# A change to a kernel

A Trainium2 kernel in Tile. Each change is traced through the code before it is run; then its result is given, and at the end why.

## The inputs

From the reference program:

~~~python
D_MODEL = 1024
BATCH = 1
SEQ = 256
DEPTH = 2
DEC_BATCH = 1
DEC_SEQ = 1024
PAST_LEN = 256
GRID_W = 64
N_HEADS = 8
N_KV = 2
HEAD_DIM = 64
GQA_G = N_HEADS // N_KV
ATT_W = N_HEADS * HEAD_DIM
KV_W = N_KV * HEAD_DIM
WINDOW = 128
BLOCK = 128
ROPE_BASE = 10000.0
LRU_W = 512
LRU_BLOCKS = 8
LRU_BD = LRU_W // LRU_BLOCKS
LRU_CONV = 4
LRU_C = 8.0
FNET_GROUPS = 4
FNET_W = 512
FNET_GD = FNET_W // FNET_GROUPS
HY_W = 512
HY_ORDER = 2
HY_CONV = 3
HY_BANDS = 16
HY_EMB = 1 + 2 * HY_BANDS
HY_HID = 64
HY_FILT = 2 * HY_ORDER * HY_W
HY_DECAY_MIN = math.log(100.0) / 1.5
HY_DECAY_MAX = math.log(100.0) / 0.3
EVEN_IN = ATT_W + 2 * KV_W + 2 * LRU_W
EVEN_OUT = ATT_W + LRU_W
ODD_IN = FNET_W + (HY_ORDER + 1) * HY_W
ODD_OUT = FNET_W + HY_W
D_FF = 4 * D_MODEL
N_MOD = 6
N_EVEN = (DEPTH + 1) // 2
N_ODD = DEPTH // 2
EPS = 1e-6
NEG = -1e30
kernel_name = 'hybrid_diffusion_prefix_step'
~~~

The reference program's inputs, by name, type and shape:

~~~text
x_prompt: float32 [1, 256, 1024]
x_sample: float32 [1, 1024, 1024]
c: float32 [1, 1024]
cache_k: float32 [1, 1, 256, 2, 64]
cache_v: float32 [1, 1, 256, 2, 64]
state_lru: float32 [1, 1, 2, 512]
c_ctx: float32 [1024]
mod_w: float32 [2, 1024, 6144]
mod_b: float32 [2, 6144]
norm_mix: float32 [2, 1024]
norm_mlp: float32 [2, 1024]
norm_final: float32 [1024]
mlp_w1: float32 [2, 1024, 4096]
mlp_w2: float32 [2, 4096, 1024]
ev_w_in: float32 [1, 1024, 1792]
ev_w_out: float32 [1, 1024, 1024]
attn_sink: float32 [1, 8]
lru_conv_w: float32 [1, 4, 512]
lru_conv_b: float32 [1, 512]
lru_w_r: float32 [1, 2, 8, 64, 64]
lru_b_r: float32 [1, 2, 512]
lru_w_i: float32 [1, 2, 8, 64, 64]
lru_b_i: float32 [1, 2, 512]
lru_lambda: float32 [1, 2, 512]
od_w_in: float32 [1, 1024, 2048]
od_w_out: float32 [1, 1024, 1024]
hy_conv_w: float32 [1, 3, 1536]
hy_conv_b: float32 [1, 1536]
hy_w1: float32 [1, 33, 64]
hy_b1: float32 [1, 64]
hy_w2: float32 [1, 64, 64]
hy_b2: float32 [1, 64]
hy_w3: float32 [1, 64, 2048]
hy_freq: float32 [1, 2, 64]
hy_log_decay: float32 [1, 2048]
hy_bias: float32 [1, 2, 512]
~~~

## The kernel

This version passes the check below. Parts that the changes do not touch are left out, as marked.

~~~python
import contextlib
import math
import numpy as np
import concourse.bass as bass
from concourse import mybir
F32 = mybir.dt.float32
F32R = mybir.dt.float32r
AF = mybir.ActivationFunctionType
ALU = mybir.AluOpType
AX = mybir.AxisListType
PSUM = bass.MemoryType.PSUM
DRAM = bass.MemoryType.DRAM
D = 1024
LP = 256
LS = 1024
NT = LP + LS
KD = D // 128
CH = [(0, 256, 0), (256, 512, 1), (768, 512, 1)]
HC = [(0, 258), (258, 512), (770, 512)]
HW = 1282
SLOTS = 32
EPS = 1e-6
RC = math.sqrt(0.5)
MAGIC = 12582912.0
TWO_PI = 2.0 * math.pi
C1 = 6.28125
C2 = TWO_PI - C1
FWD = {0: 0, 4: 1, 1: 2, 2: 5, 3: 8}
INV = {0: 11, 4: 13, 1: 15, 2: 18, 3: 21}
NBLK = 24
def _hi(a):
    u = np.ascontiguousarray(a, dtype=np.float32).view(np.uint32).astype(np.uint64)
    u = (u + 0x7FF + ((u >> 12) & 1)) & 0xFFFFF000
    return u.astype(np.uint32).view(np.float32)
def _split(a):
    h = _hi(a.astype(np.float32))
    l = _hi((a - h.astype(np.float64)).astype(np.float32))
    return h, l
# ... lines 39 to 41 left out
    def ph(f0):
        return 2 * np.pi * b[:, None] * (f0 + 8 * f[None, :]) / 2048.0
# ... lines 44 to 73 left out
def _const_arrays():
# ... lines 75 to 79 left out
    for L in (LS, LP):
# ... lines 81 to 85 left out
    for L in (LS, LP):
# ... lines 87 to 91 left out
        zs.append(np.concatenate([tn[:, None], np.cos(a), -np.sin(a)], axis=1).T)
    c["zt"] = np.concatenate([zs[0], zs[1], zs[0][:, ::-1], zs[1][:, ::-1]], axis=1).astype(np.float32)
    tn = np.zeros((128, 2, 10))
    for d in range(2):
        for tt in range(10):
            L, t0 = (LS, tt * 128) if tt < 8 else (LP, (tt - 8) * 128)
            t = t0 + np.arange(128)
            if d:
                t = L - 1 - t
            tn[:, d, tt] = -(t.astype(np.float32) / np.float32(L))
    c["ntn"] = tn.astype(np.float32)
    pos = np.arange(LS)
    row, col = (pos // 64).astype(np.float32), (pos % 64).astype(np.float32)
    inv = (np.float32(10000.0) ** (-np.arange(16, dtype=np.float32) / np.float32(16))).astype(np.float32)
    cs, sn = np.zeros((64, LS)), np.zeros((64, LS))
    for a, pp in enumerate((row, col)):
        ang = (pp[:, None] * inv[None, :]).astype(np.float32).astype(np.float64)
        for hlf in range(2):
            sl = slice(a * 32 + hlf * 16, a * 32 + hlf * 16 + 16)
            cs[sl] = np.cos(ang).T
            sn[sl] = np.sin(ang).T * (1 if hlf else -1)
    c["rope"] = np.stack([np.tile(cs, (2, 1)), np.tile(sn, (2, 1))], axis=1).astype(np.float32)
    j, q = np.meshgrid(np.arange(128), np.arange(128))
# ... lines 115 to 125 left out
def _pack(i):
    def A(x):
        return np.asarray(x)
# ... lines 129 to 138 left out
    def tiles(w):
        K, M = w.shape
        return w.reshape(K // 128, 128, M // 128, 128).transpose(2, 1, 0, 3).reshape(M // 128, 128, K)
# ... lines 142 to 159 left out
    def cht(v):
        return v.reshape(v.shape[:-1] + (v.shape[-1] // 128, 128))
    sm = []
    cw = cht(A(i["lru_conv_w"])[0])
    sm.append(cw.transpose(2, 1, 0).reshape(128, 16))
    sm.append(cht(A(i["lru_conv_b"])[0]).T)
    for n in ("lru_b_r", "lru_b_i", "lru_lambda", "state_lru"):
        sm.append(cht(A(i[n]).reshape(2, 512)).transpose(2, 1, 0).reshape(128, 8))
    o["lrus"] = np.concatenate(sm, axis=1)
    g = np.zeros((4, 128, 2, 2, 128), np.float32)
    for t, n in enumerate(("lru_w_r", "lru_w_i")):
        w = A(i[n])[0]
        for j in range(4):
# ... lines 173 to 177 left out
    o["hys"] = np.concatenate([hw.reshape(128, 36), hb], axis=1)
    o["hw1"] = A(i["hy_w1"])[0]
    w2 = A(i["hy_w2"])[0]
    bd = np.zeros((128, 128), np.float32)
    bd[:64, :64] = w2
    bd[64:, 64:] = w2
    o["hw2"] = bd
    w3 = A(i["hy_w3"])[0]
    o["hw3"] = np.concatenate([w3, w3], axis=0).reshape(128, 2, 2, 512)
    v = np.stack([A(i["hy_b1"])[0], A(i["hy_freq"])[0, 0], A(i["hy_b2"])[0], A(i["hy_freq"])[0, 1]], axis=1)
    o["hv"] = np.concatenate([v, v], axis=0)
    o["hld"] = A(i["hy_log_decay"]).reshape(1, 2, 2, 512)
    o["hbias"] = cht(A(i["hy_bias"])[0]).transpose(2, 0, 1).reshape(128, 8)
    return {k: np.ascontiguousarray(v, dtype=np.float32) for k, v in o.items()}
def f(ap):
    return ap.bitcast(F32)
def build(tc, a, out, dbg=None):
    nc = tc.nc
    V, S, G, T = nc.vector, nc.scalar, nc.gpsimd, nc.tensor
    ld = nc.sync.dma_start
    dbg = dbg or {}
    root = contextlib.ExitStack()
    cp = root.enter_context(tc.tile_pool(name="cp", bufs=1))
    tp = root.enter_context(tc.tile_pool(name="tp", bufs=4))
    wp = root.enter_context(tc.tile_pool(name="wp", bufs=2))
    gp = root.enter_context(tc.tile_pool(name="gp", bufs=SLOTS))
    dp = root.enter_context(tc.tile_pool(name="dp", bufs=1, space=DRAM))
    psum = {}
    def open_banks():
        st = contextlib.ExitStack()
        psum["b"] = st.enter_context(tc.tile_pool(name="pb", bufs=6, space=PSUM))
        psum["t"] = st.enter_context(tc.tile_pool(name="pt", bufs=2, space=PSUM))
        psum["st"] = st
    def slot(name, shape, dt=F32):
        return gp.tile(shape, dt, tag="g", name=name)
    def tmp(name, shape=(128, 512)):
        return tp.tile(list(shape), F32, tag="t", name=name)
    def bank():
        return psum["b"].tile([128, 512], F32, tag="b", name="pb")
    def tbank():
        return psum["t"].tile([128, 512], F32, tag="t", name="pt")
    def const(name, shape):
        t = cp.tile(shape, F32, name="c_" + name)
        ld(t, a[name])
        return t
    ident = const("ident", [128, 128])
    sel = const("sel", [128, 2])
    cc = const("cc", [128, 8, 2])
    mb = const("mb", [128, 2, 48])
    gn = const("gn", [128, 5, 8])
    ones = cp.tile([128, 128], F32, name="ones")
    G.memset(ones, 1.0)
    kscr = dp.tile([2, 5, 2, 128, 1024], F32, name="kscr")
    kscp = dp.tile([2, 2, 2, 128, 512], F32, name="kscp")
    xscr = dp.tile([8, 128, NT], F32, name="xscr")
    cscr = dp.tile([2, 1024], F32, name="cscr")
    qscr = dp.tile([4, 128, NT], F32, name="qscr")
    lscr = dp.tile([2, 2, 128, 1283], F32, name="lscr")
    yscr = dp.tile([8, 128, NT], F32, name="yscr")
    fscr = dp.tile([128, 10, 512], F32, name="fscr")
    x1scr = dp.tile([128, 10, 512], F32, name="x1scr")
    x2scr = dp.tile([4, 128, NT], F32, name="x2scr")
    def sub(eng, o, x, y):
        eng.tensor_tensor(o, x, y, ALU.subtract)
    def split(src, hi, lo, eng=None):
        S.copy(hi, src)
        sub(eng or V, lo, src, f(hi))
    def mm3(ps, seq):
        n = len(seq) * 3
        i = 0
        for (wh, wl), (mh, ml) in seq:
            for w, m in ((wh, mh), (wh, ml), (wl, mh)):
                T.matmul(ps, w, m, start=(i == 0), stop=(i == n - 1))
                i += 1
    st = slot("silu", [128, 8, 32])
    mod = [[cp.tile([128, 8, 2], F32, name=f"mod{l}{i}") for i in range(6)] for l in range(2)]
    macc = cp.tile([128, 6, 2, 8, 2], F32, name="macc")
    sg = cp.tile([128, 8, 2], F32, name="sg")
# ... lines 256 to 265 left out
    def modulation_pe(i):
        mss = []
        for jj in range(2):
            ps = tbank()
            for h in range(2):
                for kk in range(2):
                    w = wp.tile([128, 4, 256], F32, tag="wr", name="mw")
                    ld(w.rearrange("p k c -> p (k c)"), a["mw"][4 * i + 2 * jj + h, kk])
                    for g in range(4):
                        T.matmul(ps[32 * g:32 * g + 32, 256 * h:256 * h + 256], st[:, 4 * kk + g, :], w[:, g, :],
                                 start=(kk == 0), stop=(kk == 1))
            ms = tmp("ms")
            S.copy(ms, ps)
            mss.append(ms)
        p2 = tbank()
        for c in range(8):
            T.matmul(p2[:, 2 * c:2 * c + 2], mss[c // 4][:, 128 * (c % 4):128 * (c % 4) + 128], sel, start=True, stop=True)
        V.tensor_tensor(mod[0][i], p2[:, 0:16].rearrange("p (c s) -> p c s", s=2),
                        mb[:, 0, 8 * i:8 * i + 8].unsqueeze(2).to_broadcast([128, 8, 2]), ALU.add)
    def modulation(l, which):
        for hf in range(2):
            cb = cp.tile([128, 2, 512], F32, tag="cb", name="cb")
            for s_ in range(2):
                ld(cb[:, s_], cscr[s_:s_ + 1, 512 * hf:512 * hf + 512].to_broadcast([128, 512]))
            for i in which:
                for c2 in range(4):
                    w = wp.tile([128, 2, 512], F32, tag="wr", name="mt")
                    ld(w.rearrange("p c k -> p (c k)"), a["mt"][l, i, hf, c2])
                    for c in range(2):
                        j = tmp("mj")
                        for s_ in range(2):
                            V.scalar_tensor_tensor(j if s_ == 0 else w[:, c], w[:, c], 1.0, cb[:, s_], ALU.mult, ALU.mult,
                                                   accum_out=macc[:, i, hf, 2 * c2 + c, s_:s_ + 1])
                    yield
        for i in which:
            m = mod[l][i]
            V.tensor_tensor(m, macc[:, i, 0], macc[:, i, 1], ALU.add)
            V.tensor_tensor(m, m, mb[:, l, 8 * i:8 * i + 8].unsqueeze(2).to_broadcast([128, 8, 2]), ALU.add)
        yield
    def drain(g):
        for _ in g:
            pass
    def pull(g, n=1):
        for _ in range(n):
            next(g, None)
    def mkcoef(name, l, sc, gi):
        t = cp.tile([128, 8, 2], F32, name=name)
        V.tensor_scalar(t, mod[l][sc], 1.0, None, ALU.add)
        V.tensor_tensor(t, t, gn[:, gi].unsqueeze(2).to_broadcast([128, 8, 2]), ALU.mult)
        return t
    def load_tab(cls, inv, where):
        t0 = (INV if inv else FWD)[cls]
        nb = (2 if inv else 1) if cls in (0, 4) else 3
        r = []
        for i in range(nb):
            if where == "g":
                t = slot("tab", [128, 2, 512], F32R)
            else:
                tag = ("wr", "wh", "wl")[i]
                t = wp.tile([128, 2, 512], F32R, tag=tag, name="tab")
            G.dma_start(t, a["dft"][:, t0 + i])
            r.append(t)
        return r
    def sp2(src, name, eng=None):
        hi, lo = slot(name + "h", [128, 2, 512], F32R), slot(name + "l", [128, 2, 512], F32R)
        split(src, hi, lo, eng)
        return hi, lo
    def fwd_mm(ps, cls, tab, Ar, Ai, ri, m):
        seq = []
        for kt in range(2):
            def tb(blk, c0):
                return tab[blk][:, 0, kt * 256 + c0:kt * 256 + c0 + 128], tab[blk][:, 1, kt * 256 + c0:kt * 256 + c0 + 128]
            ar = (Ar[0][:, kt, :], Ar[1][:, kt, :])
            if cls in (0, 4):
                seq.append((tb(0, 128 * ri), ar))
            else:
                ai = (Ai[0][:, kt, :], Ai[1][:, kt, :])
                if ri == 0:
                    seq += [(tb(0, 128 * m), ar), (tb(1, 128 * m), ai)]
                else:
                    seq += [(tb(0, 128 * m), ai), (tb(2, 128 * m), ar)]
        mm3(ps, seq)
    def s4(name):
        return slot(name, [128, 2, 512])
    rcol = cp.tile([128, 2, 2, 4], F32, name="rcol")
    hbias = const("hbias", [128, 8])
    def hidden():
        sm = slot("fsm", [128, 216])
        hw2, hv, ntn, hw1 = sm[:, 0:128], sm[:, 128:132], sm[:, 132:152], sm[0:33, 152:216]
        zt = [slot(f"zt{d}", [33, NT]) for d in range(2)]
        ld(hw1, a["hw1"])
        ld(hv, a["hv"])
        for d in range(2):
            ld(zt[d], a["zt"][:, NT * d:NT * d + NT])
        ld(hw2, a["hw2"])
        ld(ntn, a["ntn"].rearrange("p d t -> p (d t)"))
        hid = None
        for lay in range(2):
            t1 = slot("sa", [128, NT])
            new = slot(f"hid{lay}", [128, NT])
            for c0, n in ((0, 512), (512, 512), (1024, 256)):
                ps = bank()
                if lay == 0:
                    for d in range(2):
                        T.matmul(ps[64 * d:64 * d + 64, 0:n], hw1, zt[d][:, c0:c0 + n], start=True, stop=True)
                else:
                    T.matmul(ps[:, 0:n], hw2, hid[:, c0:c0 + n], start=True, stop=True)
                t = t1[:, c0:c0 + n]
                V.tensor_scalar(t, ps[:, 0:n], hv[:, 2 * lay:2 * lay + 1], hv[:, 2 * lay + 1:2 * lay + 2], ALU.add, ALU.mult)
                k = slot("sn", [128, 2, 512])
                k1, k2 = k[:, 0, 0:n], k[:, 1, 0:n]
                G.tensor_scalar(k2, t, 1.0 / TWO_PI, MAGIC, ALU.mult, ALU.add)
                G.tensor_scalar(k1, k2, MAGIC, -C1, ALU.subtract, ALU.mult)
                G.tensor_scalar(k2, k2, MAGIC, -C2, ALU.subtract, ALU.mult)
                V.tensor_tensor(t, t, k1, ALU.add)
                V.tensor_tensor(t, t, k2, ALU.add)
                G.tensor_scalar(t, t, 3.1415925, -3.1415925, ALU.min, ALU.max)
                S.activation(new[:, c0:c0 + n], t, AF.Sin)
            hid = new
        hst = []
        for d in range(2):
            own, oth = slice(64 * d, 64 * d + 64), slice(64 - 64 * d, 128 - 64 * d)
            t = slot(f"hst{d}", [128, NT], F32R)
            S.copy(t[own], hid[own])
            sub(V, t[oth], hid[own], f(t[own]))
            hst.append(t)
        return hst, ntn
    class Filt:
        pass
    def filt_begin(n):
        o = Filt()
        o.n, o.E, o.O = n, {}, {}
        o.ed = s4("ed")
        ld(o.ed, a["hld"][:, :, n].to_broadcast([128, 2, 512]))
        S.activation(o.ed, o.ed, AF.Exp)
        r = s4("w3r")
        ld(r, a["hw3"][:, :, n])
        o.w3 = sp2(r, "w3")
        return o
    def filt_gen(o, q, hst, ntn):
        e, od = s4("E"), s4("O")
        o.E[q], o.O[q] = e, od
        for b in range(2):
            tt = (2 * q + b + 8) % 10
            w = s4("win")
            for d in range(2):
                S.activation(w[:, d], o.ed[:, d], AF.Exp, scale=ntn[:, 10 * d + tt:10 * d + tt + 1])
                ps = bank()
                for i in range(2):
                    T.matmul(ps, hst[d][:, tt * 128:tt * 128 + 128], o.w3[i][:, d], start=(i == 0), stop=(i == 1))
                V.tensor_tensor(w[:, d], ps, w[:, d], ALU.mult)
            G.tensor_tensor(e[:, b], w[:, 0], w[:, 1], ALU.add)
            (G if b and q % 2 else V).tensor_tensor(od[:, b], w[:, 0], w[:, 1], ALU.subtract)
    def filt_stats(o):
        n = o.n
        ps = tbank()
        for L in (1, 0):
            acc = [None, None]
            for q in ([0] if L else [1, 2, 3, 4]):
                for i, src in enumerate((o.E[q], o.O[q])):
                    sq = s4("fsq")
                    S.activation(sq, src, AF.Square)
                    if acc[i] is None:
                        acc[i] = sq
                    else:
                        (G if i else V).tensor_tensor(acc[i], acc[i], sq, ALU.add)
            for c in range(4):
                for x in range(4):
                    T.matmul(ps[:, 4 * L + c:4 * L + c + 1], acc[x // 2][:, x % 2, 128 * c:128 * c + 128], ones[:, 0:1],
                             start=(x == 0), stop=(x == 3))
        w = tp.tile([128, 4, 8], F32, tag="fv", name="fv", bufs=1)
        v, r, t, bn = [w[:, i] for i in range(4)]
        V.tensor_scalar(v, ps[:, 0:8], 0.5, EPS, ALU.mult, ALU.add)
        S.activation(t, v, AF.Sqrt)
        V.reciprocal(r, t)
        V.tensor_tensor(t, r, r, ALU.mult)
        V.tensor_tensor(t, t, v, ALU.mult)
        V.tensor_scalar(t, t, -0.5, 1.5, ALU.mult, ALU.add)
        V.tensor_tensor(r, r, t, ALU.mult)
        V.tensor_tensor(bn, v, r, ALU.mult)
        V.tensor_tensor(bn.rearrange("p (l c) -> p l c", c=4), bn.rearrange("p (l c) -> p l c", c=4),
                        hbias[:, 4 * n:4 * n + 4].unsqueeze(1).to_broadcast([128, 2, 4]), ALU.mult)
        V.tensor_copy(rcol[:, n, 0], r[:, 0:4])
        V.tensor_scalar(rcol[:, n, 1], r[:, 4:8], 4.0, None, ALU.mult)
        pr = tbank()
        T.transpose(pr[0:8, 0:128], bn, ident)
        br = tmp("brow", (8, 128))
        V.tensor_copy(br, pr[0:8, 0:128])
        row = slot("brow", [1, 1024])
        ld(row, br)
        for L in (1, 0):
            q = 0 if L else 1
            for x in (o.E[q], o.O[q]):
                V.tensor_tensor(x[0:1, 0], x[0:1, 0], row[:, 512 * L:512 * L + 512], ALU.add)
    def filt_out(dst, cls, tab, Ar, Ai, nr):
        for ri in range(2):
            kt = slot("kt", [128, nr, 512])
            for m in range(nr):
                ps = bank()
                fwd_mm(ps, cls, tab, Ar, Ai, ri, m)
                S.copy(kt[:, m, :], ps)
            ld(dst[ri], kt.rearrange("p a b -> p (a b)"))
    def filt_pre(o, odd):
        if not odd:
            x = [o.E[q] for q in range(1, 5)]
            t0, t1 = s4("t0"), s4("t1")
            G.tensor_tensor(t0, x[0], x[2], ALU.add)
            V.tensor_tensor(t1, x[1], x[3], ALU.add)
            V.tensor_tensor(x[0], x[0], x[2], ALU.subtract)
            G.tensor_tensor(x[3], x[3], x[1], ALU.subtract)
            V.tensor_tensor(x[2], t0, t1, ALU.add)
            V.tensor_tensor(t0, t0, t1, ALU.subtract)
            o.inp = {0: (x[2], None), 4: (t0, None), 2: (x[0], x[3])}
        else:
            x = [o.O[q] for q in range(1, 5)]
            t0, t1 = s4("t0"), s4("t1")
            G.tensor_tensor(t0, x[3], x[1], ALU.subtract)
            V.tensor_tensor(t1, x[1], x[3], ALU.add)
            V.scalar_tensor_tensor(x[1], t0, -RC, x[0], ALU.mult, ALU.add)
            V.scalar_tensor_tensor(x[3], t1, -RC, x[2], ALU.mult, ALU.subtract)
            V.scalar_tensor_tensor(t0, t0, RC, x[0], ALU.mult, ALU.add)
            V.scalar_tensor_tensor(t1, t1, -RC, x[2], ALU.mult, ALU.add)
            o.inp = {1: (x[1], x[3]), 3: (t0, t1)}
    def filt_cls(o, cls):
        tab = load_tab(cls, False, "w")
        r, i = o.inp[cls]
        Ar = sp2(r, "ar")
        Ai = sp2(i, "ai", G) if i is not None else None
        nr = 1 if cls in (0, 4) else 2
        filt_out(kscr[o.n, cls, :, :, 0:512 * nr], cls, tab, Ar, Ai, nr)
        if cls in (0, 4):
            Ap = sp2((o.O if cls else o.E)[0], "ap")
            filt_out(kscp[o.n, cls // 4], cls, tab, Ap, None, 1)
    class Norm:
        pass
    def norm_begin(coef, shift):
        s = Norm()
        s.coef, s.shift, s.acc, s.k, s.h = coef, shift, None, 0, []
        return s
    def norm_tile(s, k, x, defer=False):
        sq = slot("nsq", [128, NT])
        S.activation(sq, x, AF.Square)
        if s.acc is None:
            s.acc = sq
        else:
            G.tensor_tensor(s.acc, s.acc, sq, ALU.add)
        s.x = getattr(s, "x", []) + [x]
        if s.coef is not None and not defer:
            norm_h(s, k)
    def norm_h(s, k):
        x = s.x[k]
        hi, lo = slot(f"hh{k}", [128, HW], F32R), slot(f"hl{k}", [128, HW], F32R)
        for si, (c0, d0, n) in enumerate(((0, 0, 256), (256, 258, 1024))):
            S.activation(hi[:, d0:d0 + n], x[:, c0:c0 + n], AF.Copy, scale=s.coef[:, k, si:si + 1])
            V.scalar_tensor_tensor(lo[:, d0:d0 + n], x[:, c0:c0 + n], s.coef[:, k, si:si + 1], f(hi[:, d0:d0 + n]), ALU.mult, ALU.subtract)
        split(s.shift[:, k, :], hi[:, 256:258], lo[:, 256:258])
        s.h.append((hi, lo))
    def norm_end(s):
        ps = tbank()
        for t in range(10):
            T.matmul(ps[:, t:t + 1], s.acc[:, 128 * t:128 * t + 128], ones[:, 0:1], start=True, stop=True)
        w = tp.tile([128, 3, 10], F32, tag="nv", name="nv", bufs=2)
        v, r, q = w[:, 0], w[:, 1], w[:, 2]
        V.tensor_scalar(v, ps[:, 0:10], 1.0 / D, EPS, ALU.mult, ALU.add)
        S.activation(r, v, AF.Sqrt)
        V.reciprocal(r, r)
        V.tensor_tensor(q, r, r, ALU.mult)
        V.tensor_tensor(q, q, v, ALU.mult)
        V.tensor_scalar(q, q, -0.5, 1.5, ALU.mult, ALU.add)
        V.tensor_tensor(r, r, q, ALU.mult)
        R = cp.tile([128, NT], F32, tag="R", name="R")
        for c0, N, _ in CH:
            nt, t0 = N // 128, c0 // 128
            dg = tmp("dg", (128, 4, 128))[:, 0:nt]
            V.tensor_tensor(dg, ident.unsqueeze(1).to_broadcast([128, nt, 128]),
                            r[:, t0:t0 + nt].unsqueeze(2).to_broadcast([128, nt, 128]), ALU.mult)
            p2 = tbank()
            T.matmul(p2[:, 0:N], ones, dg.rearrange("p a b -> p (a b)"), start=True, stop=True)
            S.copy(R[:, c0:c0 + N], p2[:, 0:N])
        return R
    def wload(src, n=1024):
        raw = wp.tile([128, 1024], F32, tag="wr", name="wr")[:, 0:n]
        ld(raw, src)
        hi = wp.tile([128, 1024], F32R, tag="wh", name="wh")[:, 0:n]
        lo = wp.tile([128, 1024], F32R, tag="wl", name="wl")[:, 0:n]
        split(raw, hi, lo)
        return hi, lo
    def proj(w, wofs, wstride, hs, cols, nk=8, order=None):
        ps = [bank() for _ in cols]
        order = order or range(nk)
        for ki, k in enumerate(order):
            sl = slice(wofs + wstride * k, wofs + wstride * k + 128)
            for pi, (wi, hi) in enumerate(((0, 0), (0, 1), (1, 0))):
                for c, (c0, N) in enumerate(cols):
                    T.matmul(ps[c][:, 0:N], w[wi][:, sl], hs[k][hi][:, c0:c0 + N],
                             start=(ki == 0 and pi == 0), stop=(ki == nk - 1 and pi == 2))
        return ps
    NC = [(c0, N) for c0, N, _ in CH]
    def bvec(ps):
        b = tp.tile([128, 2], F32, tag="bv", name="bv", bufs=4)
        S.copy(b, ps[0][:, 256:258])
        return b
    def evac(ps, R, dst, bias=True):
        b = bvec(ps)
        for c, (c0, N, s) in enumerate(CH):
            V.tensor_tensor(dst(c0, N), ps[c][:, 0:N], R[:, c0:c0 + N], ALU.mult)
        S.activation(dst(0, 256), dst(0, 256), AF.Identity, bias=b[:, 0:1])
        S.activation(dst(256, 1024), dst(256, 1024), AF.Identity, bias=b[:, 1:2])
    def update(ps, gate, m, xold, xnew):
        for c, (c0, N, s) in enumerate(CH):
            V.scalar_tensor_tensor(xnew[:, c0:c0 + N], ps[c][:, 0:N], gate[:, m, s:s + 1],
                                   xold[:, c0:c0 + N], ALU.mult, ALU.add)
    def mlp(l, xt, s, filler, nxt):
        R = norm_end(s)
        for fc in range(8):
            us = []
            for q in range(4):
                w = wload(a["w1"][l, 4 * fc + q])
                ps = proj(w, 0, 128, s.h, HC)
                pull(filler, 3 if fc == 0 else 1)
                uh = slot("uh", [128, NT], F32R)
                ul = slot("ul", [128, NT], F32R)
                b = bvec(ps)
                for c, (c0, N, si) in enumerate(CH):
                    t = tmp("ut")[:, 0:N]
                    V.tensor_tensor(t, ps[c][:, 0:N], R[:, c0:c0 + N], ALU.mult)
                    S.activation(t, t, AF.Relu, bias=b[:, si:si + 1])
                    G.tensor_tensor(t, t, t, ALU.mult)
                    split(t, uh[:, c0:c0 + N], ul[:, c0:c0 + N])
                us.append((uh, ul))
            for cpair in range(4):
                w = wload(a["w2"][l, fc, cpair])
                for c2 in range(2):
# ... lines 599 to 601 left out
                    if fc == 7:
                        norm_tile(nxt, m, xt[m])
                pull(filler)
        drain(filler)
    def even_in(s, R, filler):
        hs = s.h
        segs = ((2, 0, 256), (261, 256, 1024))
        W2 = 1286
        ws = cp.tile([128, 52], F32, name="lrus")
        ld(ws, a["lrus"])
        cw = ws[:, 0:16].rearrange("p (j k) -> p j k", k=4)
        cb = ws[:, 16:20]
        br = ws[:, 20:28].rearrange("p (j d) -> p j d", d=2)
        bi = ws[:, 28:36].rearrange("p (j d) -> p j d", d=2)
        lam = ws[:, 36:44]
        h0 = ws[:, 44:52].rearrange("p (j d) -> p j d", d=2)
        sm = cp.tile([128, 6, 8], F32, name="lsm")
        e, sg_, s2, ac, sp, nsp = [sm[:, i] for i in range(6)]
        V.tensor_scalar(ac, lam, -1.0, None, ALU.mult)
        V.tensor_tensor(e, lam, ac, ALU.max)
        S.activation(e, e, AF.Exp, scale=-1.0)
        V.tensor_scalar(sg_, e, 2.0, None, ALU.add)
        V.reciprocal(sg_, sg_)
# ... lines 625 to 640 left out
        lst = cp.tile([128, 2, 4], F32, name="lst")
# ... lines 642 to 644 left out
        FW = slice(2, 1285)
        def T5(n):
            return slot(n, [128, W2])
        def pc(c0):
            return 2 + c0 if c0 == 0 else 5 + c0
        def pads(t):
            for z0, zn in ((0, 2), (258, 3), (1285, 1)):
                G.memset(t[:, z0:z0 + zn], 0.0)
# ... lines 653 to 730 left out
        def roped(t):
            for s0 in (0, 512):
                c0 = 256 + s0
                q = t[:, c0:c0 + 512]
                r1, r2 = tmp("r1"), tmp("r2")
                V.stream_shuffle(r1, q, smask)
                G.tensor_tensor(r1, r1, rope[1][:, s0:s0 + 512], ALU.mult)
                V.tensor_tensor(r2, q, rope[0][:, s0:s0 + 512], ALU.mult)
                G.tensor_tensor(q, r1, r2, ALU.add)
        def qkv(i, dst):
            w = wload(a["evi"][8 + i])
            ps = proj(w, 0, 128, hs, HC)
            evac(ps, R, lambda c0, N: dst[:, c0:c0 + N])
        def step(n, *gens):
            pull(filler, 3)
            for g in gens:
                pull(g, n)
# ... lines 748 to 783 left out
        def lru_tail(banks):
            for j in (2, 3):
                xc, g = T5("xc"), T5("g")
                ld(xc[:, FW], lscr[j - 2, 0])
                ld(g[:, FW], lscr[j - 2, 1])
                yield
                yield from stage_b(j, xc, g, banks)
        return kk, vt, lru_tail
    LAG = 3
    def attention(kk, vt, lru, ps_s, ps_c, ps_t):
# ... lines 794 to 801 left out
        k2, c2 = [], []
# ... lines 803 to 814 left out
        def info(qb):
            t0 = qb * 128
            if qb < 2:
                return t0, 0, 256, False
            return t0, max(256, t0 - 128), min(NT, t0 + 256), True
        def tps():
            return ps_t.tile([128, 512], F32, tag="t", name="tps")
        lru = lru(tps)
        o = [None] * 4
        def prep(p):
            q = slot("q", [128, NT])
            ld(q, qscr[p])
            qs = [slot(f"qs{h}", [128, NT], F32R) for h in range(2)]
            for h in range(2):
                own, oth = slice(64 * h, 64 * h + 64), slice(64 - 64 * h, 128 - 64 * h)
                S.copy(qs[h][own], q[own])
                sub(V, qs[h][oth], q[own], f(qs[h][own]))
            return qs
        def st1(qb, p, qs):
            t0, w0, w1, ctx = info(qb)
            nw = w1 - w0
            tn = tp.tile([128, 16], F32, tag="tn", name="tn", bufs=8)
            mx, negm, ls, rl = tn[:, 0:4], tn[:, 4:6], tn[:, 6:12].rearrange("p (h c) -> p h c", h=2), tn[:, 12:14]
            s = ps_s.tile([128, 2, 512], F32, tag="s", name="s")
# ... lines 839 to 841 left out
            if ctx:
                sc = ps_c.tile([128, 2, 256], F32, tag="c", name="sc")
# ... lines 844 to 924 left out
    def odd_in(s, R):
        hs = s.h
        hys = cp.tile([128, 48], F32, name="hys")
        ld(hys, a["hys"])
        hy2 = cp.tile([128, 8, 2, 4], F32, name="hy2")
# ... lines 930 to 945 left out
                def pc(c0):
                    return 1 + c0 if c0 == 0 else 3 + c0
# ... lines 948 to 959 left out
                def pc(c0):
                    return c0
# ... lines 962 to 983 left out
    def hyena(n, vt):
        xp_, x = vt[0], vt[1:]
        keep, acc = {}, {}
# ... lines 987 to 1006 left out
        def spectrum(cls, Ar, Ai, tab, ksrc):
            nr = 1 if cls in (0, 4) else 2
            P = [slot(nm, [128, nr, 512], F32R) for nm in ("prh", "prl", "pih", "pil")]
# ... lines 1010 to 1021 left out
        def stage_f(cls):
# ... lines 1023 to 1049 left out
            P = spectrum(cls, Ar, Ai, tab, kscr[n, cls])
# ... lines 1051 to 1054 left out
            return P, Pp
        def inv(cls, tab, P, o, emit):
            nr = 1 if cls in (0, 4) else 2
            terms = []
# ... lines 1059 to 1082 left out
        def cpy(d):
            return lambda b, ps: S.copy(d[:, b], ps)
        def pm(plus, minus, src):
            def e(b, ps):
                for o, op in ((minus, ALU.subtract), (plus, ALU.add))[::-1 if minus is src else 1]:
                    V.tensor_tensor(o[:, b], src[:, b], ps, op)
            return e
        def stage_i(cls, P, Pp):
# ... lines 1091 to 1101 left out
            elif cls == 2:
                acc["y2"], acc["y3"] = s4("y2"), s4("y3")
                inv(2, tab, P, 0, pm(acc["A"], acc["y2"], acc["A"]))
                inv(2, tab, P, 1, pm(acc["y3"], acc["B"], acc["B"]))
            elif cls == 1:
                acc["hr"], acc["hi"] = s4("hr"), s4("hi")
                inv(1, tab, P, 0, cpy(acc["hr"]))
                inv(1, tab, P, 1, cpy(acc["hi"]))
            else:
                hr, hi = acc["hr"], acc["hi"]
                r, s = s4("r"), s4("s")
                inv(3, tab, P, 0, pm(hr, r, hr))
                inv(3, tab, P, 1, pm(s, hi, hi))
                G.tensor_tensor(acc["A"], acc["A"], hr, ALU.add)
                G.tensor_tensor(acc["y2"], acc["y2"], hi, ALU.subtract)
                V.tensor_tensor(hr, r, s, ALU.subtract)
                V.tensor_tensor(hi, r, s, ALU.add)
                V.scalar_tensor_tensor(acc["B"], hr, RC, acc["B"], ALU.mult, ALU.add)
                V.scalar_tensor_tensor(acc["y3"], hi, -RC, acc["y3"], ALU.mult, ALU.add)
        seq = (0, 4, 2, 1, 3)
        prev = None
        for cls in seq:
# ... lines 1124 to 1127 left out
        stage_i(*prev)
        return [acc["P"], acc["A"], acc["B"], acc["y2"], acc["y3"]]
    def gate0(Y, vt):
        for q in range(5):
            gx = s4("gx")
            ld(gx, x1scr[:, 2 * q:2 * q + 2, :])
            (V if q % 2 else G).tensor_tensor(vt[q], Y[q], gx, ALU.mult)
    def gate1(Y):
        ys = [(slot(f"hyh{j}", [128, NT], F32R), slot(f"hyl{j}", [128, NT], F32R)) for j in range(4)]
        for q in range(5):
            gx = slot("gx", [128, 4, 256])
            ld(gx, x2scr[:, :, 256 * q:256 * q + 256].rearrange("c p t -> p c t"))
            (V if q % 2 else G).tensor_tensor(gx, Y[q].rearrange("p a (b t) -> p (a b) t", t=256), gx, ALU.mult)
            for ct in range(4):
                split(gx[:, ct, :], ys[ct][0][:, 256 * q:256 * q + 256], ys[ct][1][:, 256 * q:256 * q + 256])
        return ys
    def fnet():
        xq = []
        for q in range(5):
            t = s4("fx")
            ld(t, fscr[:, 2 * q:2 * q + 2, :])
            xq.append(t)
        fe = slot("fe", [128, 2, 512], F32R)
        G.dma_start(fe, a["feat"])
        tabs = {0: load_tab(0, False, "w"), 4: load_tab(4, False, "w"), 2: load_tab(2, True, "g") if False else load_tab(2, False, "g")}
        x = xq[1:]
        t = [s4(f"ft{i}") for i in range(4)]
        G.tensor_tensor(t[0], x[0], x[2], ALU.add)
        V.tensor_tensor(t[1], x[1], x[3], ALU.add)
        V.tensor_tensor(t[2], x[0], x[2], ALU.subtract)
        G.tensor_tensor(t[3], x[3], x[1], ALU.subtract)
        A2, I2 = sp2(t[2], "fA2"), sp2(t[3], "fI2")
        V.tensor_tensor(t[2], t[0], t[1], ALU.add)
        V.tensor_tensor(t[3], t[0], t[1], ALU.subtract)
        G0, G4, GP = sp2(t[2], "fG0"), sp2(t[3], "fG4"), sp2(xq[0], "fGP")
        def fe_w(i):
            return fe[:, 0, 128 * i:128 * i + 128], fe[:, 1, 128 * i:128 * i + 128]
        ys = []
        for ct in range(4):
            cs = slice(128 * ct, 128 * ct + 128)
            def sq(g, tb):
                return [((g[0][:, b, cs], g[1][:, b, cs]), (tb[:, 0, 256 * b:256 * b + 256], tb[:, 1, 256 * b:256 * b + 256])) for b in range(2)]
            pa = bank()
            mm3(pa[:, 0:256], sq(G0, tabs[0][0]))
            mm3(pa[:, 256:512], sq(G4, tabs[4][0]))
            pb_ = bank()
            mm3(pb_[:, 0:256], sq(A2, tabs[2][0]) + sq(I2, tabs[2][1]))
            mm3(pb_[:, 256:512], sq(I2, tabs[2][0]) + sq(A2, tabs[2][2]))
            pc = bank()
            mm3(pc[:, 0:256], sq(GP, tabs[0][0]))
            xh, xl = slot("xfh", [128, 1280], F32R), slot("xfl", [128, 1280], F32R)
            pav = pa.rearrange("p (c r f) -> p r c f", c=2, r=2)
            def ev(o, src, view=lambda z: z):
                S.copy(view(xh[:, o[0]:o[1]]), src)
                sub(V, view(xl[:, o[0]:o[1]]), src, view(f(xh[:, o[0]:o[1]])))
            def v2(z):
                return z.rearrange("p (c f) -> p c f", c=2)
# ... lines 1185 to 1203 left out
            def pm(dst_p, dst_m, uu, vv):
                V.tensor_tensor(dst_p, uu, vv, ALU.add)
                V.tensor_tensor(dst_m, uu, vv, ALU.subtract)
            pm(yS[:, 4:512:4], yS[:, 1020:512:-4], u[:, 1:128], pv[:, 1:128])
            pm(yS[:, 2:514:4], yS[:, 1022:510:-4], u[:, 128:256], pv[:, 128:256])
# ... lines 1209 to 1212 left out
            S.copy(y[:, 0:1], u[:, 512:513])
            S.copy(y[:, 128:129], pq[:, 258:259])
            ys.append(y)
        return ys
    def split_all(src, nm):
        r = []
        for j in range(4):
            h, l = slot(f"{nm}h{j}", [128, NT], F32R), slot(f"{nm}l{j}", [128, NT], F32R)
            split(src[j], h, l, G if j % 2 else V)
            r.append((h, l))
        return r
    def dump(name, ts, cols=None):
        if name in dbg:
            for k, t in enumerate(ts):
                ld(dbg[name][k], t)
    with root:
        open_banks()
        hst, ntn = hidden()
        fl = [filt_begin(0)]
        for q in range(5):
            filt_gen(fl[0], q, hst, ntn)
        for i in (1, 0):
            modulation_pe(i)
        filt_stats(fl[0])
        fl.append(filt_begin(1))
        filt_pre(fl[0], False)
        for c in (0, 4, 2):
            filt_cls(fl[0], c)
        filt_pre(fl[0], True)
        filt_gen(fl[1], 0, hst, ntn)
        filt_cls(fl[0], 1)
        filt_gen(fl[1], 1, hst, ntn)
        filt_gen(fl[1], 2, hst, ntn)
        filt_cls(fl[0], 3)
        filt_gen(fl[1], 3, hst, ntn)
        filt_gen(fl[1], 4, hst, ntn)
        filt_stats(fl[1])
        filt_pre(fl[1], False)
        for c in (0, 4, 2):
            filt_cls(fl[1], c)
        filt_pre(fl[1], True)
        n0 = norm_begin(mkcoef("cf0", 0, 1, 0), mod[0][0])
        for k in range(8):
            x = slot("x0", [128, NT])
            ld(x, a["x"][k])
            norm_tile(n0, k, x)
            if k in (2, 5):
                filt_cls(fl[1], 1 if k == 2 else 3)
        fill = modulation(0, (2,))
        kk, vt, lru = even_in(n0, norm_end(n0), fill)
        drain(fill)
        psum["st"].close()
        with contextlib.ExitStack() as at:
            attention(kk, vt, lru, *[at.enter_context(tc.tile_pool(name=f"pa{i}", bufs=2, space=PSUM)) for i in range(3)])
        open_banks()
        ys = [None] * 8
        for k in (4, 5, 6, 7, 0, 1, 2, 3):
            t = slot("yraw", [128, NT])
            ld(t, yscr[k])
            ys[k] = (slot(f"yh{k}", [128, NT], F32R), slot(f"yl{k}", [128, NT], F32R))
            split(t, *ys[k], G if k % 2 else V)
        dump("ya", [f(t[0]) for t in ys[:4]])
        dump("yl", [f(t[0]) for t in ys[4:]])
        n1 = norm_begin(None, mod[0][3])
        def fill1():
            yield from modulation(0, (4, 3))
            n1.coef = mkcoef("cf1", 0, 4, 2)
        xt = out_proj(a["evo"], ys, 0, lambda m: a["x"][m], n1, [4, 5, 6, 7, 0, 1, 2, 3], fill1())
        dump("xm0", xt)
        n2 = norm_begin(None, None)
        n2.coef, n2.shift = cp.tile([128, 8, 2], F32, name="cf2"), mod[1][0]
        def fill2():
            yield from modulation(0, (5,))
            yield from modulation(1, (1, 0, 2, 4, 3, 5))
            V.tensor_scalar(n2.coef, mod[1][1], 1.0, None, ALU.add)
            V.tensor_tensor(n2.coef, n2.coef, gn[:, 1].unsqueeze(2).to_broadcast([128, 8, 2]), ALU.mult)
# ... lines 1289 to 1293 left out
        Y = hyena(0, vt)
        gate0(Y, vt)
        fy = fnet()
        Y = hyena(1, vt)
# ... lines 1298 to 1307 left out
        R = norm_end(n4)
        for c0, N, _ in CH:
            for k in range(8):
                o = tmp("no")[:, 0:N]
                if k % 3 == 2:
                    S.activation(o, xt[k][:, c0:c0 + N], AF.Copy, scale=gn[:, 4, k:k + 1])
                    G.tensor_tensor(o, o, R[:, c0:c0 + N], ALU.mult)
                else:
# ... lines 1316 to 1318 left out
_OUTS = {
# ... lines 1320 to 1324 left out
def kernel(**inputs):
# ... lines 1326 to 1329 left out
    arrs.update(_const_arrays())
    nc = _bacc.Bacc("TRN2", target_bir_lowering=False, num_devices=1)
    arrays, a, out = {}, {}, {}
    for name, v in arrs.items():
        v = np.ascontiguousarray(v, dtype=np.float32)
        arrays[f"in_{name}_dram"] = v
        a[name] = nc.dram_tensor(f"in_{name}_dram", v.shape, F32, kind="ExternalInput").ap()
    for name, shape in _OUTS.items():
        out[name] = nc.dram_tensor(f"out_{name}_dram", shape, F32, kind="ExternalOutput").ap()
    with _tile.TileContext(nc, schedule_with_timeline_sim=True) as tc:
        build(tc, a, out)
    r = _run(nc, [arrays], core_ids=[0]).results[0]
# ... lines 1342 to 1348 left out
~~~

## The check

Each version is built for the chip and then run in the instruction-level simulator with its race detector on. The run must end, and the outputs must be finite and agree with the reference within bounds. A version can fail by a data race, a semaphore race, a deadlock, NaN or inf, wrong values, a read of memory that it has not written, or a refusal by the build. The simulator fills memory that was never written with NaN and refuses most reads of bytes that still belong to an earlier tile. Tile gives a tile its slot at its first write; tiles of one tag take their slots in the order in which the code first writes them, while other ready work may be reordered; a deadlock over slots is found when the kernel is built.

## Change 1, to the kernel above

~~~diff
--- before.py
+++ after.py
@@ -220,6 +220,14 @@
         t = cp.tile(shape, F32, name="c_" + name)
         ld(t, a[name])
         return t
+    fsm = slot("fsm", [128, 216])
+    zts = [slot(f"zt{d}", [33, NT]) for d in range(2)]
+    ld(fsm[0:33, 152:216], a["hw1"])
+    ld(fsm[:, 128:132], a["hv"])
+    for d in range(2):
+        ld(zts[d], a["zt"][:, NT * d:NT * d + NT])
+    ld(fsm[:, 0:128], a["hw2"])
+    ld(fsm[:, 132:152], a["ntn"].rearrange("p d t -> p (d t)"))
     ident = const("ident", [128, 128])
     sel = const("sel", [128, 2])
     cc = const("cc", [128, 8, 2])
@@ -350,15 +358,8 @@
     rcol = cp.tile([128, 2, 2, 4], F32, name="rcol")
     hbias = const("hbias", [128, 8])
     def hidden():
-        sm = slot("fsm", [128, 216])
-        hw2, hv, ntn, hw1 = sm[:, 0:128], sm[:, 128:132], sm[:, 132:152], sm[0:33, 152:216]
-        zt = [slot(f"zt{d}", [33, NT]) for d in range(2)]
-        ld(hw1, a["hw1"])
-        ld(hv, a["hv"])
-        for d in range(2):
-            ld(zt[d], a["zt"][:, NT * d:NT * d + NT])
-        ld(hw2, a["hw2"])
-        ld(ntn, a["ntn"].rearrange("p d t -> p (d t)"))
+        hw2, hv, ntn, hw1 = fsm[:, 0:128], fsm[:, 128:132], fsm[:, 132:152], fsm[0:33, 152:216]
+        zt = zts
         hid = None
         for lay in range(2):
             t1 = slot("sa", [128, NT])
@@ -372,14 +373,12 @@
                     T.matmul(ps[:, 0:n], hw2, hid[:, c0:c0 + n], start=True, stop=True)
                 t = t1[:, c0:c0 + n]
                 V.tensor_scalar(t, ps[:, 0:n], hv[:, 2 * lay:2 * lay + 1], hv[:, 2 * lay + 1:2 * lay + 2], ALU.add, ALU.mult)
-                k = slot("sn", [128, 2, 512])
-                k1, k2 = k[:, 0, 0:n], k[:, 1, 0:n]
-                G.tensor_scalar(k2, t, 1.0 / TWO_PI, MAGIC, ALU.mult, ALU.add)
-                G.tensor_scalar(k1, k2, MAGIC, -C1, ALU.subtract, ALU.mult)
-                G.tensor_scalar(k2, k2, MAGIC, -C2, ALU.subtract, ALU.mult)
-                V.tensor_tensor(t, t, k1, ALU.add)
-                V.tensor_tensor(t, t, k2, ALU.add)
-                G.tensor_scalar(t, t, 3.1415925, -3.1415925, ALU.min, ALU.max)
+                k = tmp("sn")[:, 0:n]
+                V.tensor_scalar(k, t, 1.0 / TWO_PI, MAGIC, ALU.mult, ALU.add)
+                V.tensor_scalar(k, k, MAGIC, None, ALU.subtract)
+                V.scalar_tensor_tensor(t, k, -C1, t, ALU.mult, ALU.add)
+                V.scalar_tensor_tensor(t, k, -C2, t, ALU.mult, ALU.add)
+                V.tensor_scalar(t, t, 3.1415925, -3.1415925, ALU.min, ALU.max)
                 S.activation(new[:, c0:c0 + n], t, AF.Sin)
             hid = new
         hst = []
@@ -394,7 +393,7 @@
         pass
     def filt_begin(n):
         o = Filt()
-        o.n, o.E, o.O = n, {}, {}
+        o.n, o.E, o.O, o.acc, o.w, o.s = n, {}, {}, [None, None], {}, {}
         o.ed = s4("ed")
         ld(o.ed, a["hld"][:, :, n].to_broadcast([128, 2, 512]))
         S.activation(o.ed, o.ed, AF.Exp)
@@ -402,37 +401,44 @@
         ld(r, a["hw3"][:, :, n])
         o.w3 = sp2(r, "w3")
         return o
-    def filt_gen(o, q, hst, ntn):
+    def filt_w(o, q, ntn):
+        o.w[q] = []
+        for b in range(2):
+            tt = (2 * q + b + 8) % 10
+            for d in range(2):
+                w = tmp("win")
+                S.activation(w, o.ed[:, d], AF.Exp, scale=ntn[:, 10 * d + tt:10 * d + tt + 1])
+                o.w[q].append(w)
+    def filt_m(o, q, hst):
         e, od = s4("E"), s4("O")
         o.E[q], o.O[q] = e, od
+        w = o.w.pop(q)
         for b in range(2):
             tt = (2 * q + b + 8) % 10
-            w = s4("win")
             for d in range(2):
-                S.activation(w[:, d], o.ed[:, d], AF.Exp, scale=ntn[:, 10 * d + tt:10 * d + tt + 1])
                 ps = bank()
                 for i in range(2):
                     T.matmul(ps, hst[d][:, tt * 128:tt * 128 + 128], o.w3[i][:, d], start=(i == 0), stop=(i == 1))
-                V.tensor_tensor(w[:, d], ps, w[:, d], ALU.mult)
-            G.tensor_tensor(e[:, b], w[:, 0], w[:, 1], ALU.add)
-            (G if b and q % 2 else V).tensor_tensor(od[:, b], w[:, 0], w[:, 1], ALU.subtract)
+                V.tensor_tensor(w[2 * b + d], ps, w[2 * b + d], ALU.mult)
+            G.tensor_tensor(e[:, b], w[2 * b], w[2 * b + 1], ALU.add)
+            (V if b and q % 2 else G).tensor_tensor(od[:, b], w[2 * b], w[2 * b + 1], ALU.subtract)
+    def filt_sq(o, q):
+        L = 0 if q else 1
+        for i, src in enumerate((o.E[q], o.O[q])):
+            sq = s4("fsq")
+            S.activation(sq, src, AF.Square)
+            if o.acc[L] is None:
+                o.acc[L] = sq
+            else:
+                (G if i else V).tensor_tensor(o.acc[L], o.acc[L], sq, ALU.add)
     def filt_stats(o):
         n = o.n
         ps = tbank()
         for L in (1, 0):
-            acc = [None, None]
-            for q in ([0] if L else [1, 2, 3, 4]):
-                for i, src in enumerate((o.E[q], o.O[q])):
-                    sq = s4("fsq")
-                    S.activation(sq, src, AF.Square)
-                    if acc[i] is None:
-                        acc[i] = sq
-                    else:
-                        (G if i else V).tensor_tensor(acc[i], acc[i], sq, ALU.add)
+            acc = o.acc[L]
+            V.tensor_tensor(acc[:, 0], acc[:, 0], acc[:, 1], ALU.add)
             for c in range(4):
-                for x in range(4):
-                    T.matmul(ps[:, 4 * L + c:4 * L + c + 1], acc[x // 2][:, x % 2, 128 * c:128 * c + 128], ones[:, 0:1],
-                             start=(x == 0), stop=(x == 3))
+                T.matmul(ps[:, 4 * L + c:4 * L + c + 1], acc[:, 0, 128 * c:128 * c + 128], ones[:, 0:1], start=True, stop=True)
         w = tp.tile([128, 4, 8], F32, tag="fv", name="fv", bufs=1)
         v, r, t, bn = [w[:, i] for i in range(4)]
         V.tensor_scalar(v, ps[:, 0:8], 0.5, EPS, ALU.mult, ALU.add)
@@ -486,16 +492,17 @@
             V.scalar_tensor_tensor(t0, t0, RC, x[0], ALU.mult, ALU.add)
             V.scalar_tensor_tensor(t1, t1, -RC, x[2], ALU.mult, ALU.add)
             o.inp = {1: (x[1], x[3]), 3: (t0, t1)}
-    def filt_cls(o, cls):
-        tab = load_tab(cls, False, "w")
-        r, i = o.inp[cls]
-        Ar = sp2(r, "ar")
-        Ai = sp2(i, "ai", G) if i is not None else None
-        nr = 1 if cls in (0, 4) else 2
-        filt_out(kscr[o.n, cls, :, :, 0:512 * nr], cls, tab, Ar, Ai, nr)
-        if cls in (0, 4):
-            Ap = sp2((o.O if cls else o.E)[0], "ap")
-            filt_out(kscp[o.n, cls // 4], cls, tab, Ap, None, 1)
+    def filt_s(o, cls):
+        r, i = o.inp[cls] if cls < 5 else ((o.O if cls == 9 else o.E)[0], None)
+        o.s[cls] = (sp2(r, "ar"), sp2(i, "ai", G) if i is not None else None)
+    def filt_k(o, cls):
+        Ar, Ai = o.s.pop(cls)
+        if cls < 5:
+            o.tab = load_tab(cls, False, "w")
+            nr = 1 if cls in (0, 4) else 2
+            filt_out(kscr[o.n, cls, :, :, 0:512 * nr], cls, o.tab, Ar, Ai, nr)
+        else:
+            filt_out(kscp[o.n, (cls - 5) // 4], cls - 5, o.tab, Ar, None, 1)
     class Norm:
         pass
     def norm_begin(coef, shift):
@@ -1228,36 +1235,71 @@
     with root:
         open_banks()
         hst, ntn = hidden()
-        fl = [filt_begin(0)]
-        for q in range(5):
-            filt_gen(fl[0], q, hst, ntn)
+        def gen(o, ahead):
+            for q in range(5):
+                if q == 0 and not o.w:
+                    filt_w(o, 0, ntn)
+                filt_m(o, q, hst)
+                if q < 4:
+                    filt_w(o, q + 1, ntn)
+                if q:
+                    filt_sq(o, q - 1)
+                yield
+            filt_sq(o, 4)
+            yield
+        fa = filt_begin(0)
+        ga = gen(fa, None)
+        drain(ga)
+        fb = filt_begin(1)
+        gb = gen(fb, None)
         for i in (1, 0):
             modulation_pe(i)
-        filt_stats(fl[0])
-        fl.append(filt_begin(1))
-        filt_pre(fl[0], False)
-        for c in (0, 4, 2):
-            filt_cls(fl[0], c)
-        filt_pre(fl[0], True)
-        filt_gen(fl[1], 0, hst, ntn)
-        filt_cls(fl[0], 1)
-        filt_gen(fl[1], 1, hst, ntn)
-        filt_gen(fl[1], 2, hst, ntn)
-        filt_cls(fl[0], 3)
-        filt_gen(fl[1], 3, hst, ntn)
-        filt_gen(fl[1], 4, hst, ntn)
-        filt_stats(fl[1])
-        filt_pre(fl[1], False)
-        for c in (0, 4, 2):
-            filt_cls(fl[1], c)
-        filt_pre(fl[1], True)
+        pull(gb)
+        filt_stats(fa)
+        pull(gb)
+        filt_pre(fa, False)
+        filt_s(fa, 0)
+        filt_s(fa, 5)
+        filt_k(fa, 0)
+        filt_s(fa, 4)
+        filt_k(fa, 5)
+        filt_s(fa, 9)
+        filt_k(fa, 4)
+        filt_s(fa, 2)
+        filt_k(fa, 9)
+        filt_pre(fa, True)
+        filt_k(fa, 2)
+        filt_s(fa, 1)
+        pull(gb)
+        filt_k(fa, 1)
+        filt_s(fa, 3)
+        pull(gb, 2)
+        filt_k(fa, 3)
+        drain(gb)
+        filt_stats(fb)
+        filt_pre(fb, False)
+        filt_s(fb, 0)
+        filt_s(fb, 5)
+        filt_k(fb, 0)
+        filt_s(fb, 4)
+        filt_k(fb, 5)
+        filt_s(fb, 9)
+        filt_k(fb, 4)
+        filt_s(fb, 2)
+        filt_k(fb, 9)
+        filt_pre(fb, True)
+        filt_k(fb, 2)
+        filt_s(fb, 1)
         n0 = norm_begin(mkcoef("cf0", 0, 1, 0), mod[0][0])
         for k in range(8):
             x = slot("x0", [128, NT])
             ld(x, a["x"][k])
             norm_tile(n0, k, x)
-            if k in (2, 5):
-                filt_cls(fl[1], 1 if k == 2 else 3)
+            if k == 2:
+                filt_k(fb, 1)
+                filt_s(fb, 3)
+            if k == 4:
+                filt_k(fb, 3)
         fill = modulation(0, (2,))
         kk, vt, lru = even_in(n0, norm_end(n0), fill)
         drain(fill)
~~~

### Trace

1. The diff, hunk by hunk.
 - After `const`: tile `fsm` [128,216] and two `zt` tiles [33,1280] (tag "g") are created and loaded by `ld` at the top of `build`.
 - `hidden`: its own loads are removed; it aliases `fsm` and `zts`. The range reduction moves to V, with `k = tmp("sn")` (tag "t", 4 slots) in place of a "g" tile.
 - `filt_begin`: new fields `acc`, `w`, `s`.
 - `filt_gen` becomes `filt_w` (four `tmp("win")` tiles per q, tag "t") and `filt_m` (tiles E and O, tag "g", and four `bank()`s). `filt_sq` accumulates squares in one "g" tile per L.
 - `filt_stats`: folds the halves of `acc`; one matmul per column instead of four.
 - `filt_cls` becomes `filt_s` (splits) and `filt_k` (table, matmuls, stores), with pseudo-classes 5 and 9 for the prefix.
 - Main sequence: generator `gen`, interleaved with `modulation_pe`, `filt_stats` and the `filt_s`/`filt_k` calls; the x loop runs `filt_k(fb, 1)` at k=2 and `filt_k(fb, 3)` at k=4.

2. Early loads. `slot` and `ld` are defined above the new block. `ld(fsm[0:33, 152:216], a["hw1"])`, `ld(fsm[:, 128:132], a["hv"])`, `ld(fsm[:, 0:128], a["hw2"])` and the load of columns 132:152 write exactly the ranges that `hidden` names. Rows 33:128 of columns 152:216 stay unwritten and unread, since `hw1` is `fsm[0:33, 152:216]`. Both `zts` are written over columns 0:1280 before the matmuls read them. Every read has its writer.

3. Range reduction. The first V op gives t/2π + MAGIC, the second subtracts MAGIC and leaves the rounded n. Then `V.scalar_tensor_tensor(t, k, -C1, t, ALU.mult, ALU.add)` gives t − n·C1, and the next line subtracts n·C2. The old code computed the same products in two steps. All operands are fp32 in SBUF on V. The `sn` tiles are [128,512] and n ≤ 512. Each is released after its last V read, and nothing holds four at once here. The values hold.

4. Squares. For q=0, `L = 0 if q else 1` gives 1, as `[0] if L` did. `o.acc[1]` takes Square(E0), then G adds Square(O0). For q=1, `o.acc[0]` takes Square(E1), and O1 and q=2..4 are added. In `filt_stats`, `V.tensor_tensor(acc[:, 0], acc[:, 0], acc[:, 1], ALU.add)` folds the halves, so one matmul per column sums all 128 partitions of E² + O². Each column of `ps[:, 0:8]` is one group with `start=True, stop=True`. The Trainium skill's PSUM page says `first_mm` clears bits and not data over the bank, so finished neighbouring columns survive. `filt_sq(o, 4)` precedes `filt_stats` for both filters, and no `acc` is None: after the first pull only fb has partial sums, and `filt_stats(fa)` reads fa's. This place closes.

5. Class order. `filt_k(fa, 0)` loads the table of class 0 and `filt_k(fa, 5)` reuses `o.tab` with `cls - 5` = 0, writing `kscp[n, 0]`. `filt_k(fa, 4)` loads the class 4 table and `filt_k(fa, 9)` reuses it, writing `kscp[n, 1]`. `filt_s(fa, 2)` splits its inputs before `filt_pre(fa, True)` replaces `o.inp`. `filt_s(fa, 9)` reads `O[0]`, which `filt_pre` never touches. `filt_s(fa, 1)` and `filt_s(fa, 3)` follow the odd `filt_pre`. The data are right.

6. Count of tag "t" in fa. `drain(ga)` runs: `filt_w(0)` takes 4 slots. `filt_m(0)` reads them: V multiplies in place, G adds into `e[:, b]`, G or V subtracts into `od[:, b]`. `filt_w(1)` takes the 4 slots again after those reads. The middle trip, q=2, repeats this: `filt_m(2)` consumes what `filt_w(2)` wrote, then `filt_w(3)` follows. For q=4 no further `filt_w` runs, so after the drain none is held. The inner order is sound, because every window's readers are written before the next `filt_w` writes its tiles.

7. Tag "t" in fb. `gb` is created but does not start. `modulation_pe(1)` and `modulation_pe(0)` use `tmp("ms")`, two each, and release them. The first `pull(gb)` then runs q=0: `filt_w(fb, 0)` takes 4, `filt_m(fb, 0)` consumes 4, `filt_w(fb, 1)` takes 4, and the generator yields. Question: does anything written before the second `pull(gb)` need a tag "t" slot?

8. The next call is `filt_stats(fa)`. It holds `br = tmp("brow", (8, 128))` and `V.tensor_copy(br, pr[0:8, 0:128])`. That is a fifth tag "t" tile against `tc.tile_pool(name="tp", bufs=4)`. The other tags of that pool, such as "fv", have their own slots. All four "t" slots belong to the q=1 windows of fb, whose last readers are in `filt_m(fb, 1)`, written only at the second `pull(gb)`, after `filt_stats(fa)`.

9. Can the scheduler bring the `filt_m(fb, 1)` work forward? Its matmuls into `bank()` and the V multiplies need neither `br` nor a "t" slot, so those may go ahead. A window is released only after `G.tensor_tensor(e[:, b], w[2 * b], w[2 * b + 1], ALU.add)` and the subtract into `od[:, b]`. These are the first writes of the q=1 tiles E and O, both of tag "g".

10. Between them and the windows, `filt_stats(fa)` writes `row = slot("brow", [1, 1024])`, also tag "g", by `ld(row, br)`. Tiles of one tag are first written in code order, so E of q=1 cannot be first written before `row`. `row` reads `br`. The loop closes: `br` waits for a window slot; the window waits for the G add into E(1); E(1) comes after `row` in tag "g"; `row` waits for `br`.

11. Would free "g" slots break it? Live "g" tiles here number about 21: `hst` 2, `fsm`, fa's ten E/O, its two accumulators, fb's `ed` and two `w3`, fb's E0 and O0, perhaps `silu`. That is below 32, so space is not the matter; the first-write order of the tag is. Free slots do not let E(1) overtake `row`. The count in step 8 also does not depend on engine timing, since the windows precede `brow` in tag "t".

12. Remaining places. Later pulls: between the second and third `pull(gb)`, and up to `drain(gb)`, only `filt_s`, `filt_k` and `filt_pre` are written, and their tiles use tags "g", "wr", "wh", "wl" and "b". `filt_stats(fb)` comes after `drain(gb)`, when no window is held. The x loop's `filt_k(fb, 1)` follows the `filt_s(fb, 1)` before the loop. `filt_k(fb, 3)` follows the `filt_s(fb, 3)` at k=2.

13. Weighing. One fault stands, and it holds on every schedule: the windows of q=1 of fb fill tag "t" while `filt_stats(fa)` needs a tile of it, and tag "g" order forbids consuming the windows first. Values, table reuse and PSUM flags show no rival fault. The forecast is that the build reports a deadlock over slots, first met at the `brow` copy in `filt_stats(fa)`.

Verdict before the run: it deadlocks (chance of passing: 4 in 100).

### Result

The version deadlocked.

~~~text
DeadlockException: Deadlock detected!
Tile tab_1010 (needed by I-1011, InstDMACopy from kernel.py::334) is waiting for a slot of tag 'wh' of pool 'wp' (bufs=2); all of that tag's slots are held by tab_763, tab_872.
Tile tab_1012 (needed by I-1013, InstDMACopy from kernel.py::334) is waiting for a slot of tag 'wl' of pool 'wp' (bufs=2); all of that tag's slots are held by tab_765, tab_874.
Tile cb_2045 (needed by I-2046, InstDMACopy from kernel.py::297) is waiting for a slot of tag 'cb' (without tag= or offset=, a tile's tag is its name) of pool 'cp' (bufs=1); all of that tag's slots are held by cb_1821.
Tile tab_761 (needed by I-762, InstDMACopy from kernel.py::334) is waiting for a slot of tag 'wr' of pool 'wp' (bufs=2); all of that tag's slots are held by tab_653, tab_703.
Tile brow_594 (needed by I-595, InstTensorCopy from kernel.py::459) is waiting for a slot of tag 't' of pool 'tp' (bufs=4); all of that tag's slots are held by win_561, win_563, win_565, win_567.
If the tiles on a line above must be live at the same time, raise bufs= for their tag or give some of them another tag.
  line 1381, in kernel: with _tile.TileContext(nc, schedule_with_timeline_sim=True) as tc:
~~~

## Trying a fix

Steps 8 to 10 found this: `brow_594` waits for tag 't' of pool 'tp' (bufs=4), held by `win_561`, `win_563`, `win_565` and `win_567`, the q=1 windows. The copy buffer `br` must leave tag "t"; a "g" slot keeps the early pull and adds no memory.

~~~diff
--- before.py
+++ after.py
@@ -456,5 +456,5 @@
         pr = tbank()
         T.transpose(pr[0:8, 0:128], bn, ident)
-        br = tmp("brow", (8, 128))
+        br = slot("brt", [8, 128])
         V.tensor_copy(br, pr[0:8, 0:128])
         row = slot("brow", [1, 1024])
~~~

`br` now precedes `row` and E of q=1 in tag "g", and waits for no window, so `filt_m(fb, 1)` can follow and release tag "t". About 24 of 32 "g" tiles are live there, and the later filter stretches count to roughly 26. No space is added. The waits on 'wr', 'wh', 'wl' and 'cb' look like consequences. The remaining risk is a fault that the build never reached, or one in left-out lines. Chance of passing: 86 in 100.

The patched version passed the check.

The run confirms that moving `br` alone ends the deadlock, and that the waits on 'wr', 'wh', 'wl' and 'cb' went with it. The patch cures the fault for the check and leaves the change whole, including the early `pull(gb)`; it gives up one "g" slot while `br` lives. The live counts of 24 and 26 were estimates, which the run bears out only as fitting. The patched version was not run on a chip.

## Why change 1 failed

The rule that decides the case is that tiles of one tag are first written in code order; it comes from the check's description. A free "g" slot therefore does not let a later tile of that tag pass `row`. That the build met the cycle through this link is read from the code.

Before the change, `w = s4("win")` used tag "g", and each window was made and consumed inside one `filt_gen`, so the `br` line was safe.

On a chip. The build stops while the instructions are being ordered, so no program exists and nothing reaches a chip.

The trace in hindsight. Steps 7 to 10 decided it and hold: windows kept over the yield, a further tile of the same tag, and the order of tag "g" blocking the readers.

Step 4 has a slip. It says "after the first pull only fb has partial sums". The q=0 trip skips `filt_sq` because of `if q:`, so `fb` still has `[None, None]`. The verdict does not depend on it.

Step 11's 21 recounts, with `silu` included: 2 + 1 + 10 + 2 + 3 + 2 + 1.

The patched version differs only at `br`, so its pass also bears out what the trace closed on values, table reuse and class order.

To carry over. When a change makes a generator create tiles in one step and consume them in the next, count that tag's slots held at each yield, and look for any tile of the same tag written between the two steps. Then check whether the consumers could be written earlier, given the first-write order of the tags they write.
